# A change to a kernel

A Trainium2 kernel in Tile. Each change is traced through the code before it is run; then its result is given, and at the end why.

## The inputs

From the reference program:

~~~python
D_MODEL = 1024
BATCH = 1
SEQ = 1024
DEPTH = 2
CHUNK = 64
Q_BLOCK = 128
ROPE_THETA = 500000.0
NORM_EPS = 1e-6
N_MIXERS = 2
DA_HEADS = 8
DA_HEAD_DIM = D_MODEL // (2 * DA_HEADS)
DA_ROT = DA_HEAD_DIM // 4
MLA_HEADS = 16
MLA_Q_RANK = 384
MLA_KV_RANK = 256
MLA_NOPE = 64
MLA_ROPE = 32
MLA_V = 64
FFN_HIDDEN = 2816
CONV_WIDTH = 3
N_DA_LAYERS = (DEPTH + N_MIXERS - 1) // N_MIXERS
N_MLA_LAYERS = DEPTH // N_MIXERS
kernel_name = "hybrid_diffattn_mla_convffn"
_drawn_inputs = setup_inputs
def setup_inputs(seed: int = 0) -> dict:
    key = jax.random.key(seed)
    ks = jax.random.split(key, 24)
    f32 = jnp.float32
    def nrm(k, shape, scale):
        return jax.random.normal(k, shape, f32) * scale
    def gain(k, shape):
        return 1.0 + 0.01 * jax.random.normal(k, shape, f32)
    mla_in = MLA_Q_RANK + MLA_KV_RANK + MLA_ROPE
    return {
        "x": jax.random.normal(ks[0], (BATCH, SEQ, D_MODEL), f32),
        "attn_norm_g": gain(ks[1], (DEPTH, D_MODEL)),
        "ffn_norm_g": gain(ks[2], (DEPTH, D_MODEL)),
        "da_w_qkv": nrm(ks[3], (N_DA_LAYERS, D_MODEL, 3 * D_MODEL), D_MODEL ** -0.5),
        "da_lam_q1": nrm(ks[4], (N_DA_LAYERS, DA_HEAD_DIM), 0.1),
        "da_lam_k1": nrm(ks[5], (N_DA_LAYERS, DA_HEAD_DIM), 0.1),
        "da_lam_q2": nrm(ks[6], (N_DA_LAYERS, DA_HEAD_DIM), 0.1),
        "da_lam_k2": nrm(ks[7], (N_DA_LAYERS, DA_HEAD_DIM), 0.1),
        "da_subln_g": gain(ks[8], (N_DA_LAYERS, 2 * DA_HEAD_DIM)),
        "da_w_o": nrm(ks[9], (N_DA_LAYERS, D_MODEL, D_MODEL), D_MODEL ** -0.5),
        "mla_w_in": nrm(ks[10], (N_MLA_LAYERS, D_MODEL, mla_in), D_MODEL ** -0.5),
        "mla_q_norm_g": gain(ks[11], (N_MLA_LAYERS, MLA_Q_RANK)),
        "mla_kv_norm_g": gain(ks[12], (N_MLA_LAYERS, MLA_KV_RANK)),
        "mla_w_uq": nrm(ks[13], (N_MLA_LAYERS, MLA_Q_RANK, MLA_HEADS * (MLA_NOPE + MLA_ROPE)), MLA_Q_RANK ** -0.5),
        "mla_w_ukv": nrm(ks[14], (N_MLA_LAYERS, MLA_KV_RANK, MLA_HEADS * (MLA_NOPE + MLA_V)), MLA_KV_RANK ** -0.5),
        "mla_w_o": nrm(ks[15], (N_MLA_LAYERS, MLA_HEADS * MLA_V, D_MODEL), (MLA_HEADS * MLA_V) ** -0.5),
        "ffn_w_up": nrm(ks[16], (DEPTH, D_MODEL, 2 * FFN_HIDDEN), D_MODEL ** -0.5),
        "ffn_conv_w": nrm(ks[17], (DEPTH, CONV_WIDTH, 2 * FFN_HIDDEN), CONV_WIDTH ** -0.5),
        "ffn_conv_b": nrm(ks[18], (DEPTH, 2 * FFN_HIDDEN), 0.01),
        "ffn_w_down": nrm(ks[19], (DEPTH, FFN_HIDDEN, D_MODEL), FFN_HIDDEN ** -0.5),
        "final_norm_g": gain(ks[20], (D_MODEL,)),
    }
def setup_inputs(seed=0):
    import zlib
    import numpy as np
    out = dict(_drawn_inputs(seed))
    spreads = {}
    factors = {'attn_norm_g': 3.952,
     'ffn_norm_g': 6.366,
     'da_subln_g': 7.177,
     'mla_q_norm_g': 8.0,
     'mla_kv_norm_g': 21.677,
     'ffn_conv_b': 6.612,
     'final_norm_g': 34.883}
    for name, (base, spread) in spreads.items():
        noise = np.random.default_rng([zlib.crc32(name.encode()), seed]).standard_normal(out[name].shape)
        drawn = base * np.exp(spread * noise) if base else spread * noise
        out[name] = __import__('jax').numpy.asarray(drawn.astype(out[name].dtype))
    for name, factor in factors.items():
        out[name] = (out[name] * factor).astype(out[name].dtype)
    return out
~~~

## The kernel

This version passes the check below. Parts that the changes do not touch are left out, as marked.

~~~python
from contextlib import ExitStack
from types import SimpleNamespace
import numpy as np
import concourse.bass as bass
import concourse.tile as tile
from concourse import mybir
from concourse.masks import make_identity
F32 = mybir.dt.float32
F32R = mybir.dt.float32r
AF = mybir.ActivationFunctionType
ALU = mybir.AluOpType
AX = mybir.AxisListType
PSUM = bass.MemoryType.PSUM
DRAM = bass.MemoryType.DRAM
P = 128
S = 1024
D = 1024
NT = S // P
KD = D // P
EPS = 1e-6
NEG = -3.0e38
DA_HEADS = 8
DA_ROT = 16
LAMBDA_INIT = 0.8 - 0.6 * float(np.exp(-0.3 * 0))
MLA_HEADS = 16
# ... lines 26 to 31 left out
def blocks(n, step=512):
    return [(a, min(step, n - a)) for a in range(0, n, step)]
class Ring:
    def __init__(self, k, *places):
        self.k, self.places, self.n = k, places, 0
    def __call__(self, shape, dt=F32):
        place = self.places[self.n % len(self.places)]
        self.n += 1
        return self.k.at(place, shape, dt)
class Trunk:
# ... lines 42 to 47 left out
        self.ps = pool("ps", space=PSUM)
        self.dr = pool("dr", space=DRAM)
        self.n = 0
        for kind, count, size in (("s", 14, 2048), ("u", 16, 1024), ("h", 14, 512)):
# ... lines 52 to 56 left out
    def t(self, pool, tag, shape, bufs, dt=F32):
        return pool.tile(shape, dt, tag=tag, bufs=bufs, name=self.name(tag))
    def at(self, place, shape, dt=F32):
# ... lines 60 to 73 left out
    def stat(self, w=1):
        return self.t(self.sm, f"st{w}", [P, w], 16)
    def big(self):
        return self.t(self.ps, "S", [P, 1024], 2)
    def bank(self, tag="b"):
        return self.t(self.ps, tag, [P, 512], 1 if tag == "u" else 3)
    def mm3(self, out, lh, ll, rh, rl, first, last, onto=False):
        mm = self.nc.tensor.matmul
        mm(out, lh, rl, start=first, stop=False, skip_group_check=onto)
        mm(out, lh, rh, start=False, stop=False, skip_group_check=onto)
        mm(out, ll, rh, start=False, stop=last, skip_group_check=onto)
    def hi(self, out, src, eng=None):
        if eng is self.nc.vector:
            eng.tensor_copy(out, src)
        else:
            self.nc.scalar.copy(out, src)
    def lo(self, out, src, hi, eng=None):
        (eng or self.nc.vector).tensor_sub(out, src, hi.bitcast(F32))
    def fetch(self, src, w):
        raw = self.raw([P, w])
        self.nc.sync.dma_start(raw, src)
        return raw
    def split(self, place, raw, eng=None):
        w = self.at(place, [P, 2, raw.shape[-1]], F32R)
        self.hi(w[:, 0, :], raw)
        self.lo(w[:, 1, :], raw, w[:, 0, :], eng or self.nc.gpsimd)
        return w[:, 0, :], w[:, 1, :]
    def scale(self, x, s, eng):
        if eng == "A":
            self.nc.scalar.mul(x, x, s)
        else:
            self.nc.gpsimd.tensor_mul(x, x, s.to_broadcast(list(x.shape)))
# ... lines 106 to 109 left out
        self.nc.scalar.activation(junk, x, AF.Square, accum_out=s)
# ... lines 111 to 122 left out
        nc.scalar.activation(v, x, AF.Identity, bias=self.eps, scale=scale)
        nc.scalar.activation(t, v, AF.Ln)
        nc.scalar.activation(r, t, AF.Exp, scale=-0.5)
# ... lines 126 to 128 left out
    def turn_blocks(self, src, dst):
        n = src.shape[-1] // P
        ps = self.bank()
# ... lines 132 to 136 left out
    def spin(self, n):
        ps = self.bank("u")
# ... lines 139 to 147 left out
        self.ident = c("ident", [P, P])
        make_identity(nc, self.ident)
        self.row = self.at("u13", [8, P])
# ... lines 151 to 180 left out
    def rope(self, ring, acc, cos, sin, half_rot, rows=P):
# ... lines 182 to 184 left out
        nc.vector.stream_shuffle(sw[:rows], acc[:rows], swap)
        nc.vector.tensor_mul(r[:rows], acc[:rows], cos[:rows])
# ... lines 187 to 189 left out
    def turn(self, ring, p, probs):
        out = []
        for g in range(p + 1):
            ps = self.bank()
            which = [(0, 0), (0, 1), (1, 0), (1, 1)] if g < p else [(0, 0), (0, 1), (1, 1)]
            for j, (kb, t) in enumerate(which):
                k = (2 * g + kb) * P
                self.nc.tensor.transpose(ps[:, j * P : (j + 1) * P], probs[t][:, k : k + P], self.ident)
            m = len(which) * P
            x = ring([P, 2, 512], F32R)
            h, l = x[:, 0, :], x[:, 1, :]
            self.hi(h[:, :m], ps[:, :m])
            self.lo(l[:, :m], ps[:, :m], h[:, :m])
            out.append((h, l))
        return out
    @staticmethod
    def key_blocks(p, pt):
        for kb in range(2 * p + 2):
            last = kb == 2 * p + 1
            w = P if last else 2 * P
            yield kb, [x[:, (kb % 2) * 256 : (kb % 2) * 256 + w] for x in pt[kb // 2]], 2 * P - w
    @staticmethod
    def run(gen, n=None):
        while gen and (n is None or n > 0):
            try:
                next(gen[0])
            except StopIteration:
                gen.pop(0)
# ... lines 218 to 254 stand in the diff
        "S0 Vm' O'' Vs' M0a L0' U0 Vp' Wh M0b E0a E0b Va' A0' I0 U1 N2''' H1' L1' Vka' Wl N3''' Vkc' Us Um C0 S1 M1b M1a E1b A1' E1a Vkd' Up +U0 Vkb' Ua I1 Uqa Uqd C1 Uqf Uqe O' X0",
        "S0 U1 X1' Uqb' M0b T2' T0' Q2'' Q1'' M0a Uc T1' H0' H1' H2' L0' L2' Uqc' L1' Q3'' E0b +U0 A0' E0a I0 Ut S1 C0 X0 M1a +U1 +Wh M1b Uh A1' E1a F'' +Us Ul E1b I1 R1'' C1 +Um A2'",
    )
    DA_SECOND = "S0 I1' Vc' Ukd' H2'' M0 L2'' A1'' C0' X0' H3'' E0b L3'' U0 A2'' E0a Wh Vt' N3'''' A3'' O'' Wl' Q2'' C1' I0 X1' U1 C0 S1 X0 Us Vh' Q1'' T0' H0' Q3'' Up F'' Um M1 Ua Wl R1'' Vl' E1b V0 E1a L0' I1 A0' Uqa R2'' R3'' Uqd Uqe Uqb C1 X1 N1'' Uqc V1 T1 T0 Uqf H0"
    DA_END = (
        "O'' d0 Up X1' S1 S0 V0 R2''' Ua R3''' M1 d1 b0 b1 M0 c0 T0' V1 E1b N1''' T2' H0' L0' E1a c1 Uka +S1 d2 Vc E0a N2''' b2 Ukb E0b N3''' T1' +U0 T3' H2' H1' +M1 I1 +U1 I0 c2 +E1b +E1a L2' L1' d3 +Us A0' +Um C1 C0 H3'",
        "S0 M0 A1'' Up Ukc' b3 E0a L3'' Ua A2'' X0' A3'' Uqa Ukd' Uqc I1 O'' X1' Q1'' Q2'' Q3'' Uqb Uqd T0' H0' Uqf F'' E0b L0' Uqe g0 c3",
        "S0 h0 M0a I0' l0 C1' C0' R1''' E0a R2''' M0b g1 A0'' Y0 E0b X1' X0' S1 R3''' h1 g2 T0' N1''' O'' y0 M1b N2''' Vt'' H0' T1' E1b Z0 M1a Vh'' E1a L0' z0 H1' l1 Vl'' L1'",
        "S0 I1' A0'' h2 C1' I0' A1'' Y1 C0' O'' M0a X1' X0' y1 g3 T0' Q1'' M0b E0a T2' H0' N3'''' T1' H1' E0b L0' I0 l2 C0 Z1 Q2'' L1' z1 H2' h3",
        "S1' M1b' E1b' Y2 M1a' g4 Q3''' A0'' L2'' y2 E1a' A1'' F''' I1' Z2 C1' X0' R1''' R2''' l3 X1' R3''' T0' g5 z2 N1''' A2'' Y3 H0' O'' h4 L0' y3 T1' l4",
        "A0'' T2'' H2'' H1'' Z3 L1'' A1'' T3'' N2'''' L2'' H3'' Y4 A2'' h5 L3'' N3'''' g6 A3'' O'' Q1'' l5 z3 Q2'' Z4 g7 f h6 Q3'' Y5 z4 F'' R1'' R2'' l6 Z5",
        "b4 h7 Y6 R3''' b5 l7 z5 c5 b6 N1''' b7 Y7 c4 Z6 Z7 N2''' N3''' c6 z6 c7 z7",
    )
    def da_steps(self, attend, units, prepare, n, extra):
        E = mybir.EngineType
        steps, first = [], n - 4
        with self.tc.manual_schedule(engines={E.PE, E.DVE, E.Activation, E.Pool}):
            for t in range(-1, first + len(self.DA_END)):
                while len(steps) < min(n, t + 2):
                    x = len(steps)
                    steps.append(attend(x))
                    steps[x].parts.update(prepare(x))
                    for name, u in zip("UV", units(x)):
                        steps[x].parts.update({name + part: f for part, f in u.items()})
                row = self.DA_SECOND if t == 1 else self.DA_SCORE[t % 4] if t < first else self.DA_END[t - first]
                for name in row.split():
                    step = t - name.count("'") + name.count("+")
                    name = name.strip("+'")
                    if name in extra:
                        extra.pop(name)()
                    elif 0 <= step < n:
                        steps[step](name)
        assert not extra and not any(s.parts for s in steps)
    def diff_attention(self, o_d, project):
# ... lines 289 to 291 left out
        self.raw = self.ring(*self.cut("s13"))
        self.w = self.ring("s8", "s9", "s10", "s11")
        R = SimpleNamespace(
            k=self.ring("u0", "u1", "u2"), qh=self.ring("u3", "u4"), v=self.ring("u5", "u6", "u7"),
            P=self.ring("u8", "u9", "u10", "u11", "u12"), pT=self.ring("u13", "u14", "u15"),
            o=self.ring("h2", "h3"), fin=self.ring("h4", "h5", "h6", "h7"),
            rope=self.ring("h8", "h9", "h10", "h11"),
        )
        R.ql = [[self.at(place, [P, 512], F32R) for place in pair] for pair in (("h0", "h1"), ("h12", "h13"))]
# ... lines 301 to 303 left out
        heads = [dict(q=[None, None], k=[None, None], v=[None, None]) for _ in range(DA_HEADS)]
        raws = {}
        def fetch_w(h, which):
            if h < DA_HEADS:
                raws[h, which] = self.fetch(a["da_wqkv"][h, which], D)
        def split_w(h, which):
# ... lines 310 to 312 left out
            def high():
                st.raw = raws.pop((h, which))
                st.w = self.w([P, 2, D], F32R)
                heads[h]["w", which] = st.w[:, 0, :], st.w[:, 1, :]
                self.hi(st.w[:, 0, :], st.raw)
            def low():
                self.lo(st.w[:, 1, :], st.raw, st.w[:, 0, :], nc.gpsimd)
                fetch_w(*{1: (h, 2), 0: (h + 1, 1), 2: (h + 1, 0)}[which])
            return dict(Wh=high, Wl=low)
        def unit(h, which, half):
            hd = heads[h]
# ... lines 324 to 341 left out
        def turn(i, kg):
            ps = part_of[i, kg] = self.bank()
            for k in range(4):
                nc.tensor.transpose(ps[:, k * P : (k + 1) * P], x[i][:, (4 * kg + k) * P : (4 * kg + k + 1) * P], self.ident)
        def parts(i, kg):
            s = slice((i % 4) * P, (i % 4 + 1) * P)
            return part_of[i, kg].rearrange("p (k s) -> p k s", s=P), [H[part][i // 4][kg][:, :, s] for part in range(2)]
        def high(i):
            for kg in range(2):
                src, (hi, lo) = parts(i, kg)
                self.hi(hi, src)
        def low(i):
            for kg in range(2):
                src, (hi, lo) = parts(i, kg)
                self.lo(lo, src, hi)
# ... lines 357 to 359 left out
        def w_high(which):
            raw = raws[0, which]
# ... lines 362 to 368 left out
        def piece(which, part, ks=range(KD)):
# ... lines 370 to 372 left out
            for k in ks:
                wh, wl = (w[:, k * P : (k + 1) * P] for w in heads[0]["w", which])
# ... lines 375 to 387 left out
        raws[0, 2] = self.at("u14", [P, D])
# ... lines 389 to 484 left out
        def prepare(t):
            h, p = divmod(t, 4)
            parts = split_w(h + 1, (1, 0, 2)[p]) if p < 3 else {}
            if t == 0:
                fetch_w(1, 0)
            return parts
        def units(t):
            h, p = divmod(t, 4)
            todo = [[(h, 1, 1), (h, 2, 1)], [(h, 0, 1), (h + 1, 1, 0)], [(h + 1, 0, 0)], [(h + 1, 2, 0)]][p]
            return [unit(*u) for u in todo if u[0] < DA_HEADS]
# ... lines 495 to 497 left out
        acc = self.bank("u")
# ... lines 499 to 507 left out
        st = SimpleNamespace()
        lo, up = slice(0, 64), slice(64, 128)
        s = slice(half * 512, (half + 1) * 512)
        def products(ks):
            if ks[0] == 0:
                st.acc = self.bank("u")
            for k in ks:
                wh, wl = (w[:, k * P : (k + 1) * P] for w in W())
                rh, rl = (H[part][half][k // 4][:, k % 4, :] for part in range(2))
                self.mm3(st.acc, wh, wl, rh, rl, k == 0, k == KD - 1)
        def copy():
            st.v = R.rope([P, 512])
            nc.scalar.copy(st.v, st.acc)
        def turn():
            st.ps = self.bank()
            for k in range(4):
                nc.tensor.transpose(st.ps[:, k * P : (k + 1) * P], st.v[:, k * P : (k + 1) * P], self.ident)
        def turned(low):
            if low:
                self.lo(hd["v"][half][:, 1, :], st.ps, hd["v"][half][:, 0, :])
            else:
                hd["v"][half] = R.v([P, 2, 512], F32R)
                self.hi(hd["v"][half][:, 0, :], st.ps)
# ... lines 531 to 556 left out
        parts = {"0": lambda: products(range(0, 4)), "1": lambda: products(range(4, 8))}
# ... lines 558 to 579 left out
        lo, up = slice(0, 64), slice(64, 128)
# ... lines 581 to 609 left out
        nc, half = self.nc, KD // 2
        tiles = [i for pair in self.PAIRS for i in pair]
        raws, todo, halves = {}, {}, []
# ... lines 613 to 618 left out
        def high(i):
            w = self.at(places[i], [P, 2, D], F32R)
            W.append((w[:, 0, :], w[:, 1, :]))
            self.hi(W[i][0], raws[i])
        def low(i):
            self.lo(W[i][1], raws.pop(i), W[i][0], nc.vector if i % 2 or i >= half else nc.gpsimd)
# ... lines 625 to 629 left out
        def split(n):
            st = todo[n]
            if n < 2:
                halves.append(os[n]([P, 2, 512], F32R))
            st.oh, st.ol = (halves[n % 2][:, part].rearrange("p (k s) -> p k s", s=P) for part in range(2))
            self.hi(st.oh, st.o)
# ... lines 636 to 645 left out
        def add(n, b):
            x = X[tiles[n]]
            if n < 4:
                x = x[:, b : b + 512]
            nc.vector.tensor_add(x, x, todo[n].y)
# ... lines 651 to 671 left out
    def project_first(self, W, o_d, os, x_src, at, early, more):
        nc = self.nc
        X = [None] * NT
# ... lines 675 to 695 left out
        first, rest = slice(0, 512), slice(512, 1024)
        ks = range(4, 8)
        tiles = [i for pair in self.PAIRS for i in pair]
        T, raws, ys, banks, tmp, r, ends = {}, {}, {}, {}, {}, {}, {}
# ... lines 700 to 707 left out
        def turn(i, which=3):
            names = ("B11", "B21") if i < 4 else ("B12", "B22")
            for name, cols in list(zip(names, (first, rest)))[which == 2 : which]:
                ps = banks[name, i % 4] = self.bank("u" if name == "B22" else "b")
                x = normed(i, cols)
                for k in range(4):
                    nc.tensor.transpose(ps[:, k * P : (k + 1) * P], x[:, k * P : (k + 1) * P], self.ident)
# ... lines 715 to 720 left out
        def high(name, q):
            self.hi(dst(name, q, 0), source(name, q))
        def low(name, q, eng=dve):
            self.lo(dst(name, q, 1), source(name, q), dst(name, q, 0), eng)
        def copy(q):
            tmp["B12", q] = sums([P, 512])
            nc.scalar.copy(tmp["B12", q], banks["B12", q])
# ... lines 728 to 739 left out
        def add(i, y, cols=slice(0, D)):
            x, to = X[i]
            dve.tensor_add(to[:, cols], x[:, cols], y[:, cols])
# ... lines 743 to 807 left out
        last, st = ys[NT - 1], SimpleNamespace()
# ... lines 809 to 862 left out
    def up(self, layer, pl, g_d, follow):
        nc, a = self.nc, self.a
        add = nc.vector.tensor_add
        ring, sums, tmp, self.raw = self.ring(*pl.w), self.ring(*pl.sums), self.ring(*pl.tmp), self.ring(*pl.raw)
        order = lambda n: (self.ORDER if n >= 7 else self.ORDER0)[n % 7]
        first, rest = slice(0, 512), slice(512, 1024)
        W, raws, made, srcs = {}, {}, {}, {}
# ... lines 870 to 898 left out
        def low(upto, eng=None):
            while done.lo <= upto:
                n = done.lo
                done.lo += 1
                if n // 7 < NF:
                    self.lo(W[n][:, 1, :], srcs.pop(n), W[n][:, 0, :], eng)
        def prepare(upto):
            for n in range(done.hi, upto + 1):
                high(n)
                low(n, nc.gpsimd)
        fetch(0)
        def part(n, eng=None):
            high(n)
            low(n, eng or nc.gpsimd)
        T, tokens, region, inner = yield SimpleNamespace(part=part)
        def products(n, out, cols, onto=False):
            w, t = W[n], T[order(n)[1]]
            for k in range(4):
                wh, wl = (w[:, part, k * P : (k + 1) * P] for part in range(2))
                rh, rl = (t[part][:, k, cols] for part in range(2))
                self.mm3(out, wh, wl, rh, rl, k == 0 and not onto, k == 3, onto)
# ... lines 920 to 936 left out
        bank = dict(A11=one[:, rest], S1=one[:, first], S3=one[:, rest], A22=two[:, first], S4=two[:, rest], A12=two[:, first])
# ... lines 938 to 944 left out
        def product(j, cols):
            out = outs.get(j, bank.get(order(j)[0]))
            if out is None:
                out = outs[j] = self.bank("u")
            outs[j] = out
            products(j, out[:, cols], cols)
# ... lines 951 to 977 left out
        before = conv(0, u)
        before.base(1)
        closing = None
        for f in range(1, NF):
            X = Y = Z = V = None
            u = gate, val = [self.at(place, [P, S]) for place in (pl.u[2:] if f % 2 else pl.u[:2])]
            for j in range(7):
                n = 7 * f + j
                if j == 0:
                    X = self.bank()
                elif j == 1:
                    Y = self.bank()
                elif j == 2:
                    two = self.big()
                    Z, V = two[:, first], two[:, rest]
# ... lines 993 to 1051 left out
    def down(self, layer, pl, g_d, x_d, done, ahead):
        nc, a = self.nc, self.a
        ring, temps = self.ring(*pl.down), self.ring(*[f"h{i}" for i in (9, 8, 3, 0, 5, 6, 7, 4, 1, 2)])
        first, rest = slice(0, 512), slice(512, 1024)
        todo = [(n, (m, *self.DOWN[m]), j) for n, (group, order) in enumerate(self.GROUPS) for m in order for j in group]
        places, blocks, made, ops = {}, {}, {}, {}
# ... lines 1058 to 1084 left out
        def high(i):
            if i < len(todo):
                n, (m, *names), j = todo[i]
                w = ops[m, j] = ring([P, 4, 512], F32R)
                for part, name in zip((0, 2), names):
                    self.hi(w[:, part, :], value(j, name))
# ... lines 1091 to 1102 left out
        at = SimpleNamespace(low=0)
        def advance(to, most=2):
# ... lines 1105 to 1110 left out
        X, raws, plain = [], [], []
# ... lines 1112 to 1172 left out
        before, region = yield
# ... lines 1174 to 1211 left out
        for name, t, cols in (("C11", 0, first), ("C12", 0, rest), ("C21", 2, first), ("C22", 2, rest)):
            C[name] = [X[t + q // 2][:, q % 2, cols] for q in range(4)]
        steps = [done(i, X[i // 2][:, i % 2, :]) for i in range(NT)]
        banks = {}
        def products(y, n, m, j, q, group):
            w, tok = ops[m, j], slice(q * P, (q + 1) * P)
            onto = m in self.ONTO
            self.mm3(y, w[:, 0, tok], w[:, 1, tok], w[:, 2, :], w[:, 3, :], j == group[0] and not onto, j == group[-1], onto)
# ... lines 1220 to 1231 left out
        def step(name, *tiles):
            for i in tiles:
                getattr(steps[i], name)()
# ... lines 1235 to 1312 left out
    def mla_input(self, W, hts, turns, v_d, heads_of):
        nc, a = self.nc, self.a
        where = {}
        for (wh, wl), blocks_of in zip(W, self.PACKS):
            off = 0
# ... lines 1318 to 1331 left out
        cT = SimpleNamespace(q=lambda part, half, k: cq2[part][half] if k == 2 else cq[part][half][:, k, :],
                             kv=lambda part, half, k: ckv[part][half][:, k, :])
# ... lines 1334 to 1336 left out
        def latents(i):
            acc = self.big()
            for k in range(KD):
                for b, m, kind in ((0, 384, "q"), (512, 288, "kv")):
                    wh, wl = where[kind, k]
# ... lines 1342 to 1349 left out
        def turn(i, nat):
            half = i // 4
            s = slice((i % 4) * P, (i % 4 + 1) * P)
            ps = self.bank()
# ... lines 1354 to 1360 left out
            ps = self.bank()
# ... lines 1362 to 1368 left out
        def values(i):
# ... lines 1370 to 1392 left out
        for i in range(NT + 2):
# ... lines 1394 to 1400 left out
            if i < NT:
                nat[i] = latents(i)
                if turns:
                    turns.pop(0)()
            if i in (1, 5):
                latent_tiles(i // 4)
            if i == 1:
                late.wv = [self.split(f"s{4 + k}", self.fetch(a["mla_wuv"][k * P : (k + 1) * P, :], D)) for k in range(2)]
                heads = heads_of(cT)
            if i == 4:
                fetch_tab(0)
            if 0 <= i - 1 < NT:
                turn(i - 1, nat.pop(i - 1))
            if i >= 2:
                values(i - 2)
            if i == 5:
                rotary(0)
                fetch_tab(1)
            if i == NT:
                rotary(1)
                heads.share(1, 1)
            if i >= 8:
                heads.early()
        return heads
    def mla_heads(self, cT, v_d, o_d):
        nc, a = self.nc, self.a
        pairs = MLA_HEADS // 2
        heads = [dict() for _ in range(MLA_HEADS)]
        W, V, raws = {}, {}, {}
        w_places = [("u2", "u3"), ("u4", "u5")]
        v_ring, q_ring, t_ring = self.ring("s13", "s4"), self.ring("s1", "s11", "s5", "s9"), self.ring("h10", "h11", "h8")
        k_places, kT = ["s0", "s10", "s12", "s8"], []
        cs = self.at("u13", [P, S])
        nc.sync.dma_start(cs, a["rope_q"])
        R = SimpleNamespace(
            P=self.ring("u12", "u6", "u7", "u8", "u9"), pT=self.ring("u0", "u1", "u10", "u11"), o=self.ring("h4", "h5", "h6", "h7"),
# ... lines 1437 to 1481 stand in the diff
                lambda: q_unit(2 * p, 0), lambda: q_unit(2 * p, 1),
# ... lines 1483 to 1491 stand in the diff
            hi, lo = (V[0][:, i, :, part, :] for part in range(2))
            y = y.rearrange("p (h e) -> p h e", e=64)
            self.hi(hi, y)
            self.lo(lo, y, hi)
        def k_tiles(n):
            kT.extend(self.at(place, [P, 2, S], F32R) for place in k_places[len(kT) : n])
        def rotary(half, t):
            k_tiles(1)
            s = slice(half * 512, (half + 1) * 512)
            for x, r0 in enumerate((64, 96)):
                self.hi(kT[0][r0 : r0 + 32, :, s], t, nc.vector if x else None)
        def share(j, half):
            k_tiles(j + 1)
            s = slice(half * 512, (half + 1) * 512)
# ... lines 1506 to 1523 stand in the diff
                return [u() for u in pair_units(0)[1::2]]
            at = (2, 3, 4, 5, 6, 7) if p == 0 else (0, 1, 3, 4, 5, 7)
            return [pair_units(p + 1)[i]() for i in range(6) if at[i] == u and p + 1 < pairs]
        def attend(t):
# ... lines 1528 to 1534 stand in the diff
            prefetch.append(step)
            self.run(work)
        return SimpleNamespace(early=early, first=first, own=own, rotary=rotary, share=share, rest=rest)
class Step:
    def __init__(self, k, R, h, p, heads):
        self.k, self.R, self.h, self.p, self.hd, self.heads = k, R, h, p, heads[h], heads
        self.l, self.probs = [], []
    def turn(self):
        self.pt = self.k.turn(self.R.pT, self.p, self.probs)
class DaStep(Step):
    def __init__(self, k, R, h, p, heads, o_d):
        super().__init__(k, R, h, p, heads)
        self.dst = o_d[h, :, (p // 2) * 512 : (p // 2 + 1) * 512]
        self.sc, self.both, self.nm, self.l, self.e, self.ps, self.pt = {}, {}, {}, {}, {}, {}, {}
        self.one, self.o, self.tile = p < 2, None, {}
        add = lambda name, f, *args: self.parts.__setitem__(name, lambda: f(*args))
        self.parts = {}
        for j in range(2):
            add(f"S{j}", self.scores, j)
            if self.one:
                add(f"M{j}", self.peak, j, 0)
            for c in range(2):
                if not self.one:
                    add(f"M{j}{'ab'[c]}", self.peak, j, c)
                add(f"E{j}{'ab'[c]}", self.exp, j, c)
            add(f"I{j}", self.invert, j)
            add(f"C{j}", self.scale, j)
            add(f"X{j}", self.mix, j)
        for g in range(p + 1):
            add(f"T{g}", self.turn, g)
            add(f"H{g}", self.high, g)
            add(f"L{g}", self.low, g)
            add(f"A{g}", self.product, g)
        add("O", self.copy)
# ... lines 1569 to 1574 left out
    def __call__(self, *names):
        for name in names:
            if name in self.parts:
                self.parts.pop(name)()
    def scores(self, j):
        k, nc, hd = self.k, self.k.nc, self.hd
# ... lines 1581 to 1583 left out
        qs = slice((i % 4) * P, (i % 4 + 1) * P)
        sc = self.sc[j] = []
        for c in range(2):
            if c == 0 or not self.one:
                ps = k.big()
            sc.append(ps[:, c * 512 : c * 512 + n] if self.one else ps[:, :n])
        self.both[j] = ps.rearrange("p (c n) -> p c n", c=2)
        for b, m in blocks(n):
            kt = hd["k"][b // 512]
# ... lines 1593 to 1595 left out
    def peak(self, j, c):
# ... lines 1597 to 1600 left out
        nm = self.nm[j]
# ... lines 1602 to 1604 left out
        else:
            sc = self.sc[j][c]
            nc.vector.memset(sc[0:64, n - 64 : n], NEG)
            nc.vector.tensor_reduce(nm[:, c : c + 1], sc, axis=AX.X, op=ALU.max, negate=True)
    def exp(self, j, c):
# ... lines 1610 to 1617 left out
        k.nc.scalar.activation(e, self.sc[j][c], AF.Exp, bias=self.nm[j][:, c : c + 1], accum_out=self.l[j][:, c : c + 1])
    def invert(self, j):
        k = self.k
        l = self.l[j]
        k.nc.vector.reciprocal(l, l)
        k.nc.vector.tensor_scalar_mul(l[:, 1:2], l[:, 1:2], k.neglam)
    def scale(self, j):
        self.k.scale(self.e[j][0], self.l[j][:, 0:1], "P" if self.one else "A")
# ... lines 1626 to 1628 left out
    def turn(self, g):
        k = self.k
        ps = k.bank()
        which = [(0, 0), (0, 1), (1, 0), (1, 1)] if g < self.p else [(0, 0), (0, 1), (1, 1)]
        for j, (kb, t) in enumerate(which):
            c = (2 * g + kb) * P
            k.nc.tensor.transpose(ps[:, j * P : (j + 1) * P], self.e[t][0][:, c : c + P], k.ident)
        self.ps[g] = ps[:, : len(which) * P]
    def high(self, g):
        x = self.R.pT([P, 2, 512], F32R)
        m = self.ps[g].shape[-1]
        self.pt[g] = x[:, 0, :], x[:, 1, :]
        self.k.hi(x[:, 0, :m], self.ps[g])
    def low(self, g):
        m = self.ps[g].shape[-1]
        h, l = self.pt[g]
        self.k.lo(l[:, :m], self.ps[g], h[:, :m])
    def product(self, g):
# ... lines 1647 to 1649 left out
        for kb, (ah, al), c0 in k.key_blocks(p, {x: self.pt.get(x, self.pt[g]) for x in range(p + 1)}):
# ... lines 1651 to 1653 left out
    def copy(self):
        p = self.p
        if p % 2 == 0:
            self.hd["o", p // 2] = self.R.o([P, 512])
        self.out = self.hd["o", p // 2]
        self.k.nc.scalar.copy(self.out[:, (p % 2) * 256 : (p % 2 + 1) * 256], self.o)
# ... lines 1660 to 1670 left out
    def total(self):
        k = self.k
        self.ss = k.bank()
        k.nc.tensor.matmul(self.ss, k.ones, self.sl, start=True, stop=False)
        k.nc.tensor.matmul(self.ss, k.ones, self.sh, start=False, stop=True)
    def root(self, x):
        k, act = self.k, self.k.nc.scalar.activation
        if x == 0:
            self.r, self.tmp = self.R.fin([P, 512]), self.R.fin([P, 512])
            act(self.tmp, self.ss, AF.Ln, bias=k.eps, scale=1.0 / P)
        elif x == 1:
            act(self.r, self.tmp, AF.Exp, scale=-0.5)
        else:
            act(self.tmp, self.r, AF.Square, scale=(0.5 / P) ** 0.5)
    def newton(self, x):
        k, stt = self.k, self.k.nc.vector.scalar_tensor_tensor
        if x == 0:
            stt(self.tmp, self.ss, EPS * P, self.tmp, ALU.add, ALU.mult)
        elif x == 1:
            stt(self.r, self.tmp, 1.5, self.r, ALU.subtract, ALU.mult)
        else:
            stt(self.r, self.out, k.g_sub, self.r, ALU.mult, ALU.mult)
            k.nc.sync.dma_start(self.dst, self.r)
class MlaStep(Step):
    def __init__(self, k, R, h, p, heads, V, o_d):
# ... lines 1696 to 1741 stand in the diff
        nc = tc.nc
        k.constants()
        dram = lambda name, shape: k.dr.tile(shape, F32, name=name)
        o_d = [dram(f"o_d{l}", [KD, P, S]) for l in range(2)]
        v_d = dram("v_d", [KD, P, NT, P])
        x_d = [dram(f"x_d{l}", [S, D]) for l in range(3)]
        g_d = [dram(f"g_d{l}", [NF, P, S]) for l in range(2)]
        units = lambda *ids: [f"u{i}" for i in ids]
        slots = lambda *ids: [f"s{i}" for i in ids]
        halves = lambda *ids: [f"h{i}" for i in ids]
        def pieces(slot):
            cut = []
            def piece(i):
                if not cut:
                    cut.extend(k.cut(slot))
                return cut[i]
            return [lambda: piece(0), lambda: piece(1)]
        def prefetcher(w_o, W, places, later):
            raws = []
            half = KD // 2
            def step():
                while raws:
                    W.append(k.split(places[len(W)], raws.pop(0), nc.vector if len(W) % 2 else None))
                while len(W) + len(raws) < half and len(raws) < 2:
                    i = len(W) + len(raws)
                    raws.append(k.fetch(w_o[i * P : (i + 1) * P, :], D))
            def finish():
                while raws or len(W) < half:
                    step()
                for i, place in zip(range(half, KD), later):
                    raws.append(k.at(place, [P, D]))
                    nc.sync.dma_start(raws[-1], w_o[i * P : (i + 1) * P, :])
            def rest():
                if raws:
                    W.append(k.split(places[len(W)], raws.pop(0), nc.vector))
            return step, finish, rest
        W = []
        first = {}
# ... lines 1780 to 1783 left out
        X = [None] * NT
        project = lambda *os: k.project_tokens(a["da_w_o"], W, slots(*range(8)), units(10, 11, 12, 13), o_d[0], a["x"], X, at, os)
        k.diff_attention(o_d[0], project)
        k.raw = k.ring("u14", "u15")
        pl = SimpleNamespace(
            T=dict(B11=slots(0, 1), B21=slots(2, 3), B22=slots(8, 9), T1=slots(12, 13), T2=slots(10, 11), T3=slots(4, 5), T4=slots(6, 7)),
            w=units(12, 13, 11, 10, 0, 1), sums=halves(9, 10, 11, 3, 8, 0), tmp=halves(1, 2, 4, 5, 6, 7), u=units(8, 9, 2, 3), t=units(6, 7),
            raw=units(14, 15, 4, 5),
# ... lines 1792 to 1794 left out
        pl.units = [["u12", s8[1], s9[1], "u6", "u7"], units(4, 9, 0, 5, 8), ["u1", "u14", "u11", s8[0], "u2"], ["u13", "u15", "u10", s9[0], "u3"]]
# ... lines 1796 to 1802 left out
        def part_in(hi, lo, j):
            raw = in_raws[j]
# ... lines 1805 to 1807 left out
        def ahead(m, pl):
# ... lines 1809 to 1825 left out
        def done(i, x):
# ... lines 1827 to 1838 left out
            def turn():
                ht = ht_ring([P, 2, KD, P], F32R)
                hts.append(ht)
                for k0 in (0, 4):
                    k.turn_blocks(x[:, k0 * P : (k0 + 4) * P], lambda part: ht[:, part, k0 : k0 + 4, :])
# ... lines 1844 to 1850 left out
        k.raw = k.ring("u14", "u15")
        heads = k.mla_input(W_in, hts, turns, v_d, lambda cT: k.mla_heads(cT, v_d, o_d[1]))
        W = []
        step, finish, rest = prefetcher(a["mla_w_o"], W, slots(2, 3, 6, 7, 1, 10, 0, 11), units(6, 7, 8, 9))
# ... lines 1855 to 1857 left out
        X = k.project_first(W, o_d[1], k.ring(*halves(0, 1, 2, 3)), x_d[1], lambda q, i: k.at(next(places), [P, D]), 0, rest)
        pl = SimpleNamespace(
            T=dict(B11=slots(4, 9), B21=slots(12, 8), B22=slots(5, 13), T1=slots(6, 7), T2=slots(2, 3), T3=slots(10, 11), T4=slots(0, 1)),
            w=units(6, 7, 9, 8, 2, 3), sums=halves(9, 10, 11, 3, 8, 0), tmp=halves(1, 2, 4, 5, 6, 7), u=units(0, 1, 12, 13), t=units(10, 11),
            raw=units(14, 15, 4, 5),
# ... lines 1863 to 1865 left out
        pl.units = [["u6", s5[1], s13[1], "u10", "u11"], units(4, 1, 2, 5, 0), ["u3", "u14", "u9", s5[0], "u12"], ["u7", "u15", "u8", s13[0], "u13"]]
# ... lines 1867 to 1893 left out
        def ahead(m, pl):
# ... lines 1895 to 1907 left out
def layouts(x, attn_norm_g, ffn_norm_g, da_w_qkv, da_lam_q1, da_lam_k1, da_lam_q2, da_lam_k2,
# ... lines 1909 to 1927 left out
    kv = mla_w_ukv[0].reshape(2, P, KD, 2, 128)
# ... lines 1929 to 1931 left out
    ], axis=-1))
# ... lines 1933 to 1963 left out
~~~

## The check

Each version is built for the chip and then run in the instruction-level simulator with its race detector on. The run must end, and the outputs must be finite and agree with the reference within bounds. A version can fail by a data race, a semaphore race, a deadlock, NaN or inf, wrong values, a read of memory that it has not written, or a refusal by the build. The simulator fills memory that was never written with NaN and refuses most reads of bytes that still belong to an earlier tile. Tile gives a tile its slot at its first write; tiles of one tag take their slots in the order in which the code first writes them, while other ready work may be reordered; a deadlock over slots is found when the kernel is built.

## Change 1, to the kernel above

~~~diff
--- before.py
+++ after.py
@@ -218,37 +218,30 @@
                 continue
             if n is not None:
                 n -= 1
-    def steps(self, attend, units, prepare, n, apart=False):
-        steps = []
-        for t in range(n + 2):
-            now = before = None
-            u = []
-            if t < n:
-                now = attend(t)
-                steps.append(now)
-                prepare(t)
-                u = units(t)
-                now.scores(0)
-            if 0 < t <= n:
-                before = steps[t - 1]
-            alone = u[:-1] if apart else []
-            if alone:
-                u = u[-1:]
-            self.run(alone or u, 2 if alone else 1)
-            if before:
-                before.turn()
-            self.run(alone)
-            if now:
-                now.weigh(0)
-                now.scores(1)
-            self.run(u)
-            if before:
-                before.product()
-            if now:
-                now.weigh(1)
-            if t >= 2:
-                steps[t - 2].finish()
-            yield
+    MLA_PLAIN = "f w x g y z k s r p S0 N0 E0 U0 V0 G0 T0' H0' L0' T1' H1' L1' T2' H2' L2' T3' H3' L3' R0 P0 S1 N1 E1 Uh0 Um Uh Ul Ul0 Uh1 Ul1 Vh0 Vm Vh Vl Vl0 Vh1 Vl1 Gm Gh Gl A0' A1' A2' A3' c' d' R1 P1"
+    def mla_steps(self, attend, units, prepare, n):
+        E = mybir.EngineType
+        steps = {}
+        def step(x):
+            if x not in steps and 0 <= x < n:
+                steps[x] = attend(x)
+                steps[x].parts.update(prepare(x))
+                for name, parts in zip("UVG", units(x)):
+                    steps[x].parts.update({name + part: f for part, f in parts.items()})
+        def row(t, names):
+            for name in names.split():
+                x = t - name.count("'") + name.count("+")
+                step(x)
+                if 0 <= x < n:
+                    steps[x](name.strip("+'"))
+        for t in range(n + 1):
+            step(t)
+            row(t, self.MLA_PLAIN)
+            if t != n:
+                yield
+        assert not any(s.parts for s in steps.values())
+        yield
+        yield
     DA_SCORE = (
         "S0 S1 M0 Up O'' R2''' V0 X1' R3''' N1''' M1 T1' Ua E0a H1' L1' Uka E1a T0' H0' T2' Ukb Ukc V1 E0b L0' I0 E1b A0' N2''' T3'",
         "S0 I1' Vc' Ukd' H2'' M0 L2'' A1'' C0' X0' H3'' E0b L3'' U0 A2'' E0a Wh Vt' N3'''' A3'' O'' Wl' Q2'' C1' I0 X1' U1 C0 S1 X0 Us Vh' Wl Q1'' T0' H0' Q3'' Up F'' Um M1 Ua R1'' Vl' E1b V0 E1a L0' I1 A0' Uqa R2'' R3'' Uqd Uqe Uqb C1 X1 N1'' Uqc V1 T1 T0 Uqf H0",
@@ -1437,45 +1430,54 @@
         )
         def fetch_w(p):
             raws["w"] = self.fetch(a["mla_w"][p], D)
-        def split_w(p):
-            raw = raws["w"]
+        def high_w(p):
             W[p] = [self.at(x, [P, D], F32R) for x in (w_places[p % 2] if p else self.cut("s9"))]
-            self.hi(W[p][0], raw)
-            self.lo(W[p][1], raw, W[p][0], nc.gpsimd)
+            self.hi(W[p][0], raws["w"])
+        def low_w(p):
+            self.lo(W[p][1], raws["w"], W[p][0], nc.gpsimd)
         def fetch_v(p):
             raws["v"] = self.fetch(v_d[p].rearrange("p k e -> p (k e)"), D)
-        def split_v(p):
+        def high_v(p):
             rv = raws["v"].rearrange("p (k h e) -> p k h e", h=2, e=64)
-            V[p] = v = v_ring([P, NT, 2, 2, 64], F32R)
-            self.hi(v[:, :, :, 0, :], rv)
-            self.lo(v[:, :, :, 1, :], rv, v[:, :, :, 0, :], nc.gpsimd)
+            V[p] = v_ring([P, NT, 2, 2, 64], F32R)
+            self.hi(V[p][:, :, :, 0, :], rv)
+        def low_v(p):
+            rv = raws["v"].rearrange("p (k h e) -> p k h e", h=2, e=64)
+            self.lo(V[p][:, :, :, 1, :], rv, V[p][:, :, :, 0, :], nc.gpsimd)
         def q_unit(h, half):
-            if half == 0:
-                heads[h]["q"] = q_ring([P, 2, S], F32R)
-            q = heads[h]["q"]
-            acc = self.bank()
-            off = (h % 2) * 384
-            for k in range(3):
-                wh, wl = (w[:, off + k * P : off + (k + 1) * P] for w in W[h // 2])
-                self.mm3(acc, wh, wl, cT.q(0, half, k), cT.q(1, half, k), k == 0, k == 2)
-            yield
+            st = SimpleNamespace()
             s = slice(half * 512, (half + 1) * 512)
-            t = t_ring([P, 512])
-            nc.vector.tensor_mul(t, acc, cs[:, s])
-            self.hi(q[:, 0, s], t)
-            self.lo(q[:, 1, s], t, q[:, 0, s], nc.gpsimd if h > 1 else None)
+            def products():
+                if half == 0:
+                    heads[h]["q"] = q_ring([P, 2, S], F32R)
+                st.q = heads[h]["q"]
+                st.acc = self.bank()
+                off = (h % 2) * 384
+                for k in range(3):
+                    wh, wl = (w[:, off + k * P : off + (k + 1) * P] for w in W[h // 2])
+                    self.mm3(st.acc, wh, wl, cT.q(0, half, k), cT.q(1, half, k), k == 0, k == 2)
+            def turned():
+                st.t = t_ring([P, 512])
+                nc.vector.tensor_mul(st.t, st.acc, cs[:, s])
+            return {
+                "0": products, "m": turned, "h": lambda: self.hi(st.q[:, 0, s], st.t),
+                "l": lambda: self.lo(st.q[:, 1, s], st.t, st.q[:, 0, s], nc.gpsimd if h > 1 else None),
+            }
         def k_unit(p, half):
-            acc = self.bank()
-            for k in range(2):
-                wh, wl = (w[:, 768 + k * P : 768 + (k + 1) * P] for w in W[p])
-                self.mm3(acc, wh, wl, cT.kv(0, half, k), cT.kv(1, half, k), k == 0, k == 1)
-            yield
+            st = SimpleNamespace()
             s = slice(half * 512, (half + 1) * 512)
-            for j in range(2):
-                k = heads[2 * p + j]["k"] = kT[(2 * p + j) % 4]
-                src = acc[j * 64 : j * 64 + 64]
-                self.hi(k[0:64, 0, s], src)
-                self.lo(k[0:64, 1, s], src, k[0:64, 0, s])
+            def products():
+                st.acc = self.bank()
+                for k in range(2):
+                    wh, wl = (w[:, 768 + k * P : 768 + (k + 1) * P] for w in W[p])
+                    self.mm3(st.acc, wh, wl, cT.kv(0, half, k), cT.kv(1, half, k), k == 0, k == 1)
+            def high(j):
+                heads[2 * p + j]["k"] = kT[(2 * p + j) % 4]
+                self.hi(heads[2 * p + j]["k"][0:64, 0, s], st.acc[j * 64 : j * 64 + 64])
+            def low(j):
+                k = heads[2 * p + j]["k"]
+                self.lo(k[0:64, 1, s], st.acc[j * 64 : j * 64 + 64], k[0:64, 0, s])
+            return {"0": products, "h0": lambda: high(0), "l0": lambda: low(0), "h1": lambda: high(1), "l1": lambda: low(1)}
         def pair_units(p):
             return [
                 lambda: k_unit(p, 0), lambda: k_unit(p, 1),
@@ -1483,9 +1485,12 @@
                 lambda: q_unit(2 * p + 1, 0), lambda: q_unit(2 * p + 1, 1),
             ]
         fetch_w(0)
-        split_w(0)
+        high_w(0)
+        low_w(0)
         def first(*which):
-            self.run([pair_units(0)[x]() for x in which])
+            for x in which:
+                for part in pair_units(0)[x]().values():
+                    part()
         def own(i, y):
             if i == 0:
                 V[0] = v_ring([P, NT, 2, 2, 64], F32R)
@@ -1506,18 +1511,24 @@
             self.hi(kT[j][64:128, :, s], kT[0][64:128, :, s])
         def prepare(t):
             p, u = divmod(t, 8)
+            parts = {}
             if t == 0:
-                fetch_w(1)
+                parts["f"] = lambda: fetch_w(1)
             if t == 1:
-                split_w(1)
-                k_tiles(4)
+                parts.update(w=lambda: high_w(1), x=lambda: low_w(1), k=lambda: k_tiles(4))
             if 3 <= t < 7:
-                share(2 + (t - 3) // 2, (t - 3) % 2)
-            for at, ahead, f in ((2, 1, fetch_v), (4, 1, split_v), (5, 2, fetch_w), (7, 2, split_w)):
-                if u == at and p + ahead < pairs:
-                    f(p + ahead)
+                parts["s"] = lambda: share(2 + (t - 3) // 2, (t - 3) % 2)
+            if u == 2 and p + 1 < pairs:
+                parts["g"] = lambda: fetch_v(p + 1)
+            if u == 4 and p + 1 < pairs:
+                parts.update(y=lambda: high_v(p + 1), z=lambda: low_v(p + 1))
+            if u == 5 and p + 2 < pairs:
+                parts["f"] = lambda: fetch_w(p + 2)
+            if u == 7 and p + 2 < pairs:
+                parts.update(w=lambda: high_w(p + 2), x=lambda: low_w(p + 2))
             if t >= 4 * MLA_HEADS - 10:
-                prefetch[0]()
+                parts["r"] = lambda: prefetch[0]()
+            return parts
         def units(t):
             p, u = divmod(t, 8)
             if t == 0:
@@ -1528,7 +1539,7 @@
             h, u = divmod(t, 4)
             return MlaStep(self, R, h, ((3, 2, 1, 0) if h + 1 == MLA_HEADS else (1, 0, 3, 2))[u], heads, V, o_d)
         prefetch = []
-        work = [self.steps(attend, units, prepare, 4 * MLA_HEADS)]
+        work = [self.mla_steps(attend, units, prepare, 4 * MLA_HEADS)]
         def early():
             self.run(work, 1)
         def rest(step):
@@ -1696,46 +1707,86 @@
         super().__init__(k, R, h, p, heads)
         self.V = V
         self.dst = o_d[h // 2, (h % 2) * 64 : (h % 2) * 64 + 64, (p // 2) * 512 : (p // 2 + 1) * 512]
+        self.sc, self.nm, self.pt, self.ps, self.o = {}, {}, {}, {}, None
+        self.parts = {}
+        add = lambda name, f, *args: self.parts.__setitem__(name, lambda: f(*args))
+        for j in range(2):
+            for name, f in zip("SNERP", (self.scores, self.peak, self.exp, self.invert, self.weigh)):
+                add(f"{name}{j}", f, j)
+        for g in range(p + 1):
+            for name, f in zip("THLA", (self.turn, self.high, self.low, self.product)):
+                add(f"{name}{g}", f, g)
+        add("c", self.copy)
+        add("d", self.total)
+    def __call__(self, name):
+        if name in self.parts:
+            self.parts.pop(name)()
     def scores(self, j):
-        k, nc = self.k, self.k.nc
+        k = self.k
         i = 2 * self.p + j
         n = (i + 1) * P
         q, kt = self.hd["q"], self.hd["k"]
         qs = slice(i * P, (i + 1) * P)
-        nm, l = k.stat(), k.stat()
+        self.sc[j] = sc = k.big()[:, :n]
+        for b, m in blocks(n):
+            k.mm3(sc[:, b : b + m], q[:, 0, qs], q[:, 1, qs], kt[:, 0, b : b + m], kt[:, 1, b : b + m], True, True)
+    def peak(self, j):
+        nc, sc = self.k.nc, self.sc[j]
+        n = sc.shape[-1]
+        self.nm[j] = self.k.stat()
+        nc.vector.memset(sc[0:64, n - 64 : n], NEG)
+        nc.vector.tensor_reduce(self.nm[j], sc, axis=AX.X, op=ALU.max, negate=True)
+    def exp(self, j):
+        sc, l = self.sc[j], self.k.stat()
+        n = sc.shape[-1]
         if j == 0 or n > 512:
             self.e = self.R.P([P, S])
-        sc, e = k.big()[:, :n], self.e[:, :n] if n > 512 else self.e[:, j * 512 : j * 512 + n]
-        for b, m in blocks(n):
-            k.mm3(sc[:, b : b + m], q[:, 0, qs], q[:, 1, qs], kt[:, 0, b : b + m], kt[:, 1, b : b + m], True, True)
-        nc.vector.memset(sc[0:64, n - 64 : n], NEG)
-        nc.vector.tensor_reduce(nm, sc, axis=AX.X, op=ALU.max, negate=True)
-        nc.scalar.activation(e, sc, AF.Exp, bias=nm, accum_out=l)
+        e = self.e[:, :n] if n > 512 else self.e[:, j * 512 : j * 512 + n]
+        self.k.nc.scalar.activation(e, sc, AF.Exp, bias=self.nm[j], accum_out=l)
         self.l.append(l)
         self.probs.append(e)
+    def invert(self, j):
+        self.k.nc.vector.reciprocal(self.l[j], self.l[j])
     def weigh(self, j):
-        nc, l, e = self.k.nc, self.l[j], self.probs[j]
-        nc.vector.reciprocal(l, l)
-        self.k.scale(e, l[:, 0:1], "P")
-    def product(self):
+        self.k.scale(self.probs[j], self.l[j][:, 0:1], "P")
+    def turn(self, g):
+        self.ps[g] = self.k.bank()
+        for j, (kb, t) in enumerate(self.blocks(g)):
+            b = (2 * g + kb) * P
+            self.k.nc.tensor.transpose(self.ps[g][:, j * P : (j + 1) * P], self.probs[t][:, b : b + P], self.k.ident)
+    def blocks(self, g):
+        return [(0, 0), (0, 1), (1, 0), (1, 1)] if g < self.p else [(0, 0), (0, 1), (1, 1)]
+    def high(self, g):
+        x = self.R.pT([P, 2, 512], F32R)
+        m = len(self.blocks(g)) * P
+        self.pt[g] = x[:, 0, :], x[:, 1, :]
+        self.k.hi(x[:, 0, :m], self.ps[g][:, :m])
+    def low(self, g):
+        m = len(self.blocks(g)) * P
+        h, l = self.pt[g]
+        self.k.lo(l[:, :m], self.ps[g][:, :m], h[:, :m])
+    def product(self, g):
         k, nc, h, p = self.k, self.k.nc, self.h, self.p
-        cols = slice((p % 2) * 256, (p % 2 + 1) * 256)
-        half = p // 2
-        first = ("o", half) not in self.hd
-        if first:
-            self.hd["o", half] = self.R.o([64, 512])
-        t = self.hd["o", half]
-        o = k.bank("u")[:, :256]
+        if g == 0:
+            if ("o", p // 2) not in self.hd:
+                self.hd["o", p // 2] = self.R.o([64, 512])
+                self.first = True
+            else:
+                self.first = False
+            self.o = k.bank("u")[:, :256]
         for kb, (ah, al), c0 in k.key_blocks(p, self.pt):
-            v = self.V[h // 2][:, kb, h % 2].rearrange("p a e -> p (a e)")
-            nc.tensor.matmul(o[:, c0:], v, al, start=kb == 0, stop=False)
-            nc.tensor.matmul(o[:, c0:], v, ah, start=False, stop=kb == 2 * p + 1)
-        nc.scalar.copy(t[:, cols], o[64:128])
-        nc.vector.tensor_add(t[:, cols], t[:, cols], o[0:64])
-        if not first:
-            nc.scalar.dma_start(self.dst, t)
-    def finish(self):
-        pass
+            if kb // 2 == g:
+                v = self.V[h // 2][:, kb, h % 2].rearrange("p a e -> p (a e)")
+                nc.tensor.matmul(self.o[:, c0:], v, al, start=kb == 0, stop=False)
+                nc.tensor.matmul(self.o[:, c0:], v, ah, start=False, stop=kb == 2 * p + 1)
+    def copy(self):
+        self.t = self.hd["o", self.p // 2][:, (self.p % 2) * 256 : (self.p % 2 + 1) * 256]
+        self.k.nc.scalar.copy(self.t, self.o[64:128])
+    def total(self):
+        nc = self.k.nc
+        nc.vector.tensor_add(self.t, self.t, self.o[0:64])
+        if not self.first:
+            nc.scalar.dma_start(self.dst, self.hd["o", self.p // 2])
 def kernel_body(tc, a, out):
     with ExitStack() as ctx:
         k = Trunk(tc, ctx, a)
~~~

### Trace

1. The diff, hunk by hunk.
   - `steps` is replaced by `MLA_PLAIN` and `mla_steps`, a name-driven emitter.
   - `split_w` and `split_v` become `high_*` and `low_*`, touching `raws`, `W`, `V` and the raw ring.
   - `q_unit` and `k_unit` become dicts of closures, using PSUM tag "b", `q_ring`, `t_ring` and `kT`.
   - `first` runs those dicts in order.
   - `prepare` returns parts f w x k s g y z r.
   - `work` calls `mla_steps`.
   - `MlaStep` is cut into S N E R P T H L A c d, touching tags "S", "b", "u", "st1", the rings `R.P`, `R.pT`, `R.o`, and the DMA to `o_d`.

2. Does every part get called exactly once? `row` computes `x = t - name.count("'") + name.count("+")`, creates step x only for `0 <= x < n`, and calls the stripped name. At t=0 the primed names give x=-1 and are skipped. At t=64, `step(64)` does nothing, plain names are skipped, and primed names serve step 63. A middle trip, t=10 (p=1, u=2), runs g, S0, N0, E0, then T/H/L of step 9, then R0 P0 S1 N1 E1, A' c' d', R1 P1. Own parts are S,N,E,R,P for 0 and 1, T,H,L,A for g up to p (at most 3), c and d; all stand in the row. A k unit as U has 0, h0, l0, h1, l1; a q unit as U, V or G has 0, m, h, l. The row holds `Uh0 Um Uh Ul Ul0 Uh1 Ul1`. Only t=0 returns three units, `pair_units(0)[1::2]`, which are k, q, q. V and G therefore need only 0, m, h, l, which are present. The token `p` matches no part and is harmless. The assert on leftover parts holds.

3. Do part names collide within a step? Units prefix U, V, G; the step uses S N E R P T H L A c d; `prepare` uses other lowercase letters. In `prepare`, "f" is set at t=0 or u=5, and "w" at t=1 or u=7, so neither is set twice. The lambdas capture that call's own `t`, `p`, `u`. No collision exists.

4. The yields. The old generator yielded n+2 times. The new one yields 64 times in the loop and twice after it. `early` takes one row at i=8 and one at i=9; `rest` appends `prefetch` before `self.run(work)` drains the remainder. "r" first appears at t=54, long after the two early rows, so `prefetch[0]` exists.

5. Raw buffers. `high_w(0)` and `low_w(0)` are traced before t=0 emits `fetch_w(1)`, so `raws["w"]` is still pair 0's. At t=1, w and x read pair 1's. In pair p, g at u=2 is consumed by y, z at u=4, and f at u=5 by w, x at u=7. No fetch intervenes under the same key. From t=54, `prefetch` adds fetches, but the last w split is at p=5 and the last v split at t=52, so nothing older is displaced unread.

6. W and V placement. W[p+2] lands at u=7 on `w_places[p % 2]`, where W[p] sat. Units of pair p use W[p] and ran in pair p-1 (for pair 0, in `first` or at t=0), so the last read is earlier in the code. V[p+1] is written at u=4 on the place of V[p-1], whose last reader is A' of step 8p-1, emitted at t=8p. Both are read-then-overwrite in program order, which Tile's dependencies keep.

7. K and Q readiness. At t=0, S0 precedes the unit copies `Uh0` and `Vh`. Step 0 has p=1, so i=2,3 and n=384, 512; it needs columns below 512 only, while the t=0 units write half 1 (512 to 1024). Step 2, p=3, is the first to read half 1, after those writes. Which indices `first` receives sits in an omitted line; its body runs each dict as 0, m, h, l or 0, h0, l0, h1, l1, so values are written before they are read. For pair 1, k units run at t=2,3 and `share` covers rows 64 to 128 at t=3..6, after `k` builds the tiles at t=1; head 2 starts at t=8. For p=1, k units at t=8,9 overwrite kT[0] and kT[1], whose last scores were at t=7. Q heads cycle through four places, so pair p+1 avoids pair p.

8. Could PSUM tag "b" with three slots deadlock? At t=0, U0, V0, G0 hold all three; T' is absent there, and their readers Uh.., Vm, Gm need no "b" slot. `S1` uses tag "S". In a later row with p=3 before it, U0 holds one slot, then T0'..T3' follow. T0' is freed by H0', L0', which precede T2' in the code. Suppose T2' had to take U's slot instead: it would wait for Um, or Uh0 to Ul1, and these read U's bank and write `t_ring` or `kT`, none depending on T2'. No manual schedule encloses `mla_steps`, so such ready work may move ahead. There is no cycle.

9. Is the tile "S" pair held too long? S0, N0, E0 complete one use before S1. Two slots suffice, and the PSUM count is unchanged: 4 + 3 + 1 banks.

10. Transposes and probabilities. P1 of step t ends row t, and T' of that step comes in row t+1, so the scaled values are read. E0 takes a new `R.P` tile before T' of the previous step; live tiles are at most two old plus one new, of five. E1's tile comes after T'. For p<2, E1 reuses the tile at columns from 512, with n at most 512. In the last group, probs[0] is read only at block 2p, inside its (2p+1)*128 columns.

11. Split product. `key_blocks` evaluates `pt[kb // 2]` for every kb even in A0'. Would a key be missing? All H' precede A0' in the row, so `pt` is complete. Each A handles `kb // 2 == g`; kb runs 0, 1, …, 2p+1 across A0'..Ap', with `start` only at kb=0. The Trainium skill's PSUM page says a start clears the bank's written bits and later matmuls accumulate where bits are set. Only "u" is written by these, one group open, so the last block's `o[:, 128:]` adds onto set columns. `self.o` is set at g==0 and kept.

12. Output. `self.first` is set in A0' before d reads it. Orders (1,0,3,2) and (3,2,1,0) both fill two 256-column parts of a half before the store. `copy` is ScalarE reading PSUM 64 to 128, then VectorE adds one PSUM input: legal. The GpSimd operations `scale` and `lo` touch SBUF only in the moved code; q's `lo` uses `st.t`, an SBUF tile.

13. Attribute clashes: method `blocks` is reached as `self.blocks(g)`, while `scores` calls the global `blocks(n)`. `self.first` and `self.t` hide no method, and `self.l`, `self.probs` come from the base as lists appended at E0, E1 before R and P index them.

14. No fault was met. The riskiest new access is A0' walking `self.pt` for all groups, closed by every H' standing before `A0'` in `MLA_PLAIN`; next is the U bank held across T', closed by readers independent of T'. The forecast is that the version passes.

Verdict before the run: it passes the check (chance of passing: 90 in 100).

### Result

The version passed the check.

## Why change 1 passed

A near version read memory that it had not written, or went out of bounds:

~~~text
RuntimeError: Attempt to read data for sbuf tensor s11_1931_11670 (id: 1402) accessed memory that's potentially conflicting with
  - s11_1881_11357 (line 58, 
~~~

From that version to this one:

~~~diff
--- before.py
+++ after.py
@@ -219,5 +219,5 @@
             if n is not None:
                 n -= 1
-    MLA_PLAIN = "f w x g y z k s r p S0 N0 E0 U0 V0 T0' H0' L0' T1' H1' L1' T2' H2' L2' T3' H3' L3' R0 P0 S1 N1 E1 Uh0 Um Uh Ul Ul0 Uh1 Ul1 Vh0 Vm Vh Vl Vl0 Vh1 Vl1 A0' A1' A2' A3' c' d' R1 P1"
+    MLA_PLAIN = "f w x g y z k s r p S0 N0 E0 U0 V0 G0 T0' H0' L0' T1' H1' L1' T2' H2' L2' T3' H3' L3' R0 P0 S1 N1 E1 Uh0 Um Uh Ul Ul0 Uh1 Ul1 Vh0 Vm Vh Vl Vl0 Vh1 Vl1 Gm Gh Gl A0' A1' A2' A3' c' d' R1 P1"
     def mla_steps(self, attend, units, prepare, n):
         E = mybir.EngineType
@@ -227,5 +227,5 @@
                 steps[x] = attend(x)
                 steps[x].parts.update(prepare(x))
-                for name, parts in zip("UV", units(x)):
+                for name, parts in zip("UVG", units(x)):
                     steps[x].parts.update({name + part: f for part, f in parts.items()})
         def row(t, names):
~~~

The easiest break is a unit that never gets a name. At t=0 `return [u() for u in pair_units(0)[1::2]]` gives three units: `k_unit(0, 1)`, `q_unit(0, 1)` and `q_unit(1, 1)`. `zip` stops at the shorter argument, so `zip("UV", units(x))` loses the third without an error, and `assert not any(s.parts for s in steps.values())` cannot see a unit that never entered `parts`. Here `zip("UVG", units(x))` and `G0`, `Gm`, `Gh`, `Gl` in `MLA_PLAIN` emit it; later t have at most one unit, since `at` holds six distinct values.

The near version's message names s11. `q_ring` is `self.ring("s1", "s11", "s5", "s9")`, so head 1's q most likely sits there, half 0 being written by `first`, whose indices are left out. Columns 512 to 1024 would then stay unwritten, and `scores` of head 1 reads them from t=6 (p=3, i=6). The bytes still belonged to `s11_1881_11357`. The reading instruction is cut off the message, so the pair is likely, not named. The rule, most reads of bytes an earlier tile still owns are refused, comes from the check. The kernel before the change was safe because `self.run(u)` ran every unit in the list; `apart` was False there, so `alone` was empty.

On a chip. No chip run of this version is shown, and a pass in the simulator leaves that open.

The trace in hindsight. The forecast was right. Step 2 decided it: three units at t=0, and `G0 Gm Gh Gl` in the row. It did not test what `zip` does to a surplus unit, and the assert it cites does not guard that; step 14 ranked A0' as riskiest, while the near run failed over the third unit.

One step is false, in a detail. Step 6: "W[p+2] lands at u=7 on `w_places[p % 2]`, where W[p] sat". For p=0, W[0] sits on `self.cut("s9")`, not on u2 and u3; it holds from p=1.

Step 7 rested on left-out lines for `first`, step 8 partly for the absence of an enclosing manual schedule. The result settles step 8's slot doubt and the reads in steps 7, 10 and 11 for the simulator.

To carry over. When a list of generators becomes named parts through `zip` with a string of prefixes, count the longest list against the prefixes and against the names in the emission row: a leftover assert on the parts cannot see a unit that `zip` dropped.
